# A change to a kernel

A Trainium2 kernel in Tile for eight cores. Each change is traced through the code before it is run; then its result is given, and at the end why.

## The inputs

From the reference program:

~~~python
D_MODEL = 2048
BATCH = 1
SEQ = 256
DEPTH = 1
ATTN_WIDTH = D_MODEL // 2
RWKV_WIDTH = D_MODEL - ATTN_WIDTH
ATTN_HEAD_DIM = 64
ATTN_HEADS = ATTN_WIDTH // (2 * ATTN_HEAD_DIM)
RWKV_HEAD_SIZE = 64
RWKV_HEADS = RWKV_WIDTH // RWKV_HEAD_SIZE
DECAY_LORA = 64
ICLR_LORA = 64
GATE_LORA = 160
D_FF = 5632
Q_BLOCK = 128
LN_EPS = 1e-5
ATTN_NORM_EPS = 1e-5
GN_EPS = 64e-5
ATTN_COLS = 3 * ATTN_WIDTH
RWKV_COLS = 3 * RWKV_WIDTH + DECAY_LORA + ICLR_LORA + GATE_LORA
IN_COLS = ATTN_COLS + RWKV_COLS
kernel_name = "hymba_diffattn_rwkv7_macaron_deepnorm"
~~~

The reference program's inputs, by name, type and shape, before any split over the cores:

~~~text
x: bfloat16 [1, 256, 2048]
ffn1_w_gate: bfloat16 [1, 2048, 5632]
ffn1_w_up: bfloat16 [1, 2048, 5632]
ffn1_w_down: bfloat16 [1, 5632, 2048]
ln1_g: bfloat16 [1, 2048]
ln1_b: bfloat16 [1, 2048]
w_in: bfloat16 [1, 2048, 6432]
lambda_q1: bfloat16 [1, 64]
lambda_k1: bfloat16 [1, 64]
lambda_q2: bfloat16 [1, 64]
lambda_k2: bfloat16 [1, 64]
attn_norm_g: bfloat16 [1, 128]
rwkv_mu: bfloat16 [1, 3360]
rwkv_w0: bfloat16 [1, 1024]
rwkv_w2: bfloat16 [1, 64, 1024]
rwkv_a0: bfloat16 [1, 1024]
rwkv_a2: bfloat16 [1, 64, 1024]
rwkv_g2: bfloat16 [1, 160, 1024]
rwkv_k_k: bfloat16 [1, 1024]
rwkv_k_a: bfloat16 [1, 1024]
rwkv_r_k: bfloat16 [1, 16, 64]
rwkv_gn_g: bfloat16 [1, 1024]
rwkv_gn_b: bfloat16 [1, 1024]
w_out: bfloat16 [1, 2048, 2048]
ln2_g: bfloat16 [1, 2048]
ln2_b: bfloat16 [1, 2048]
ffn2_w_gate: bfloat16 [1, 2048, 5632]
ffn2_w_up: bfloat16 [1, 2048, 5632]
ffn2_w_down: bfloat16 [1, 5632, 2048]
ln3_g: bfloat16 [1, 2048]
ln3_b: bfloat16 [1, 2048]
~~~

## The kernel

This version passes the check below. Parts that the changes do not touch are left out, as marked.

~~~python
import numpy as np
import ml_dtypes
import concourse.bass as bass
from concourse import mybir
DEBUG = None
GROUPS = [list(range(8))]
BF = mybir.dt.bfloat16
F32 = mybir.dt.float32
ACTF = mybir.ActivationFunctionType
ALU = mybir.AluOpType
AX = mybir.AxisListType
ALPHA = 2.0 ** 0.25
# ... lines 13 to 17 left out
def input_shard_spec():
    spec = {}
    for n in ("ffn1", "ffn2"):
        spec[n + "_w_gate"] = (None, None, ALL)
        spec[n + "_w_up"] = (None, None, ALL)
        spec[n + "_w_down"] = (None, ALL, None)
    for n in ("w0", "a0", "k_k", "k_a", "gn_g", "gn_b", "r_k"):
        spec["rwkv_" + n] = (None, ALL) if n != "r_k" else (None, ALL, None)
    for n in ("w2", "a2", "g2"):
        spec["rwkv_" + n] = (None, None, ALL)
    return spec
def _consts():
    i = np.arange(128)
    same = (i[:, None] // 64) == (i[None, :] // 64)
    c = {}
    c["ident"] = np.eye(128)
    c["blkones"] = same.astype(float)
    c["blkind"] = (i[:, None] // 64 == np.arange(2)[None, :]).astype(float)
    strict = same & (i[:, None] < i[None, :])
    incl = same & (i[:, None] <= i[None, :])
    c["maskk"] = np.concatenate([strict, incl], 1).astype(float)
    c["maskb"] = np.concatenate([-1.0 * strict, 1.0 * incl], 1)
    c["maskx"] = -1.0 * (same & (i[:, None] > i[None, :]))
    c["reset"] = np.broadcast_to((i[None, :] % 64 != 0), (128, 128)).astype(float)
    names, off, cols = {}, 0, []
    for k, v in c.items():
        names[k] = (off, v.shape[1])
        off += v.shape[1]
        cols.append(v)
    return names, np.concatenate(cols, 1).astype(ml_dtypes.bfloat16)
def _bias_table():
    t = np.zeros((8, 128, 384), np.float64)
    q = np.arange(128)
    k = np.arange(256)
    for h in range(8):
        slope = 2.0 ** (-(h + 1))
        for half, (lo, n) in enumerate(((0, 128), (128, 256))):
            dist = (q[:, None] + 128 * half) - k[None, :n]
            t[h, :, lo:lo + n] = np.where(dist >= 0, -8.0 * slope * dist, -1e30)
    return t.astype(ml_dtypes.bfloat16)
def kernel(tc, ins, outs):
    nc = tc.nc
    V, S, P, T, SY = nc.vector, nc.scalar, nc.gpsimd, nc.tensor, nc.sync
    pid = nc.sync.partition_id()
    out = outs[0]
    def nosync(later, earlier):
        tc.add_manual_dep(later.ins, earlier.ins.name,
                          mybir.DependencyInfo(mybir.DependencyClass.NoSync, mybir.DependencyReason.DATA),
                          reason="order in bank")
    names, carr = _consts()
    cdram = nc.inline_tensor(carr, name="kconsts")
    bdram = nc.inline_tensor(_bias_table(), name="kbias")
    i = np.arange(128)
    adram = nc.inline_tensor(((i[:, None] % 16) == (i[None, :] % 16)).astype(np.float32) / 8.0, name="kavg")
    from contextlib import ExitStack
    with ExitStack() as es:
        cp = es.enter_context(tc.sbuf_pool(name="const", bufs=1))
# ... lines 75 to 108 stand in the diff
        wcol = {}
        for nm, base in (("k", 4096), ("r", 3072), ("v", 5120), ("aq", 0), ("ak", 1024), ("av", 2048)):
            t = wp.tile([128, 16, 128], BF, name="w_" + nm)
            SY.dma_start(out=t[:], in_=win[:, bass.ds(pid * 128 + base, 128)].rearrange("(k p) f -> p k f", p=128))
            wcol[nm] = t
        wo = []
        for j in range(2):
# ... lines 116 to 144 stand in the diff
        V.tensor_scalar(drv[:, 3:4], pc("k_a"), -0.5, 1.0, ALU.mult, ALU.add)
        w0h, a0h, kah, omka = (drv[:, j:j + 1] for j in range(4))
        lora2 = cp.tile([128, 128], BF, name="lora2")
        nc.gpsimd.dma_start(out=lora2[0:64, :], in_=ins["rwkv_w2"][0])
        nc.gpsimd.dma_start(out=lora2[64:128, :], in_=ins["rwkv_a2"][0])
        g2a = cp.tile([128, 128], BF, name="g2a")
        g2b = cp.tile([32, 128], BF, name="g2b")
        nc.gpsimd.dma_start(out=g2a[:], in_=ins["rwkv_g2"][0, 0:128, :])
        nc.gpsimd.dma_start(out=g2b[:], in_=ins["rwkv_g2"][0, 128:160, :])
        gnb = cp.tile([128, 2, 128], BF, name="gnb")
        nc.gpsimd.dma_start(out=gnb[:, 0, :], in_=ins["rwkv_gn_g"][0].partition_broadcast(128))
        nc.gpsimd.dma_start(out=gnb[:, 1, :], in_=ins["rwkv_gn_b"][0].partition_broadcast(128))
        ang = cp.tile([128, 128], BF, name="ang")
        nc.gpsimd.dma_start(out=ang[:], in_=ins["attn_norm_g"][0].partition_broadcast(128))
        ang8 = cp.tile([128, 128], F32, name="ang8")
        V.tensor_scalar(ang8[:], ang[:], 1.0 - LAMBDA_INIT, None, ALU.mult)
# ... lines 161 to 189 stand in the diff
        V.tensor_tensor(lt[:, 1, :], lq[:, 2, :], lq[:, 3, :], ALU.mult)
        ls = cp.tile([128, 2], F32, name="ls")
        V.tensor_reduce(ls[:], lt[:], axis=AX.X, op=ALU.add)
        le = cp.tile([128, 2], F32, name="le")
        S.activation(le[:], ls[:], ACTF.Exp)
# ... lines 195 to 201 stand in the diff
                ps = psum([128, 4, 128], BF, "sm")
                for k in range(4):
                    T.transpose(ps[:, k, :], xtok[h][:, (q * 4 + k) * 128:(q * 4 + k + 1) * 128], C["ident"])
                (V.tensor_copy if h else S.copy)(xT[h][:, q * 4:(q + 1) * 4, :], ps[:])
        evac_flip = [0]
        def evac(o, i_):
            evac_flip[0] ^= 1
            if evac_flip[0]:
                V.tensor_copy(o, i_)
            else:
                S.copy(o, i_)
        def gateup(rhs_of, gu, halves, acc, ks):
            for k in ks:
                wt = gu[k // 2][:, k % 2, :]
                for h in halves:
                    first = {}
                    for m in range(11):
                        b, r = divmod(m, 4)
                        lhsT = wt[:, m * 128:(m + 1) * 128]
                        o = acc[h][b][:, r, :]
                        rhs = rhs_of(k, h)
                        if len(rhs.shape) == 3:
                            o = o.rearrange("p (r t) -> p r t", t=16)
                        mm = T.matmul(o, lhsT, rhs, start=(k == 0 and r == 0), stop=(k == 15), skip_group_check=True)
                        if k == 0:
                            if r == 0:
# ... lines 228 to 235 stand in the diff
            S.activation(sil[64:128, 0:4, :], acc[0][0:64, :, :], ACTF.Silu)
            S.activation(sil[0:64, 1:5, :], acc[0][64:128, :, :], ACTF.Silu)
            S.activation(sil[64:128, 4:6, :], acc[1][0:64, 0:2, :], ACTF.Silu)
            S.activation(sil[0:64, 5, :], acc[1][64:128, 0, :], ACTF.Silu)
            V.tensor_tensor(hT[64:128, 0, :], sil[64:128, 0, :], acc[1][64:128, 1, :], ALU.mult)
            V.tensor_tensor(hT[:, 1:3, :], sil[:, 1:3, :], acc[1][:, 2:4, :], ALU.mult)
            V.tensor_tensor(hT[:, 3:6, :], sil[:, 3:6, :], acc[2][:, 0:3, :], ALU.mult)
            return hT
        def down(hT, wd):
            y = ap.tile([128, 2048], BF, name="y", tag="y", bufs=2)
            for fc in range(4):
                ps = psum([128, 512], F32, "sm")
                for j in range(6):
                    sl = slice(0, 128) if j > 0 else slice(64, 128)
                    T.matmul(ps[:], hT[sl, j, :], wd[j][sl, fc * 512:(fc + 1) * 512], start=(j == 0), stop=(j == 5))
                evac(y[:, fc * 512:(fc + 1) * 512], ps[:])
            return y
        def a2a(y):
            r = ap.tile([128, 8, 256], BF, name="rcv", tag="rcv", bufs=2)
            with tc.collective(replica_groups=GROUPS, shared_outs=[r[:]], sems=1) as cc:
                inc = cc.remote_dma_broadcast_einops(r[:], y[:], remote_sem=cc.sems[0],
                                                     rearrange="R (S t) (c f) -> S (c t) R f", sizes=dict(c=8, t=16))
                cc.wait_inc(cc.sems[0], inc, acquire=[r[:]])
            return r
        def ag(src):
            r = ap.tile([128, 8, 256], BF, name="xall", tag="xall", bufs=2)
            with tc.collective(replica_groups=GROUPS, shared_outs=[r[:]], sems=1) as cc:
# ... lines 263 to 270 stand in the diff
            V.scalar_tensor_tensor(z[:], ps[:], coef, res[:], ALU.mult, ALU.add)
            st = ap.tile([128, 16], F32, name="st", tag="st", bufs=2)
# ... lines 273 to 341 stand in the diff
            pv = psum([128, 128], BF)
            T.transpose(pv[:], vT[:], C["ident"])
            S.copy(vat[:, h, :], pv[:])
        def attn(h):
            nk = 128 * (h + 1)
            boff = 0 if h == 0 else 128
            es_ = ap.tile([128, 2, 256], F32, name="es", tag="es", bufs=1)
            sm = ap.tile([128, 8], F32, name="asm", tag="asm", bufs=2)
            for m in range(2):
                ps = psum([128, 256], F32)
                sl = slice(64 * m, 64 * m + 64)
                T.matmul(ps[:, 0:nk], qk[sl, 0, 128 * h:128 * h + 128], qk[sl, 1, 0:nk], start=True, stop=False)
                T.matmul(ps[:, 0:nk], C["ident"], biast[:, boff:boff + nk], start=False, stop=True)
# ... lines 355 to 363 left out
            pst = psum([128, 2, 128], BF)
# ... lines 365 to 369 left out
            for j in range(h + 1):
                T.matmul(po[:], pT[:, j, :], vat[:, j, :], start=(j == 0), stop=(j == h))
            sq = ap.tile([128, 128], F32, name="asq", tag="asq", bufs=1)
            sn = ap.tile([128, 4], F32, name="asn", tag="asn", bufs=2)
            V.tensor_scalar(sq[:], po[:], 2.0 ** 70, -(2.0 ** 70), ALU.min, ALU.max)
            S.activation(sq[:], sq[:], ACTF.Square, scale=2.0 ** -32, accum_out=sn[:, 0:1])
            V.tensor_scalar(sn[:, 1:2], sn[:, 0:1], 1.0 / 128, ATTN_EPS * 2.0 ** -64, ALU.mult, ALU.add)
            V.tensor_scalar(sn[:, 3:4], sn[:, 0:1], 2.0 ** 64, 2.0 ** -32, ALU.is_lt, ALU.mult)
            P.tensor_tensor(sn[:, 2:3], sn[:, 1:2], mhalf[:, 0:1], ALU.pow)
            V.tensor_tensor(sn[:, 2:3], sn[:, 2:3], sn[:, 3:4], ALU.mult)
            ob = ap.tile([128, 128], BF, name="aob", tag="aob", bufs=1)
            V.scalar_tensor_tensor(ob[:], po[:], sn[:, 2:3], ang8[:], ALU.mult, ALU.mult)
            pst2 = psum([128, 128], BF)
            T.transpose(pst2[:], ob[:], C["ident"])
# ... lines 384 to 399 stand in the diff
            S.activation(lsb[0:64, :], ls0[0:64, :], ACTF.Tanh)
            V.tensor_copy(lsb[64:128, :], ls0[64:128, :])
# ... lines 402 to 450 stand in the diff
            V.tensor_tensor(c2(AR[:, 0, :]), c2(kk[:]), Pt[:, :, 0:64], ALU.mult)
            V.tensor_tensor(c2(AR[:, 1, :]), c2(rf), Pt[:, :, 1:65], ALU.mult)
            Kt = tmp([128, 128], BF, "Kt")
            V.tensor_tensor(Kt[:], km[:], iP[:], ALU.mult)
            Bt = tmp([128, 128], BF, "Bt")
            V.tensor_tensor(Bt[:], bt[:], iP[:], ALU.mult)
            rk = tmp([128, 128], BF, "rk")
            V.scalar_tensor_tensor(rk[:], rf, pc("r_k"), km[:], ALU.mult, ALU.mult)
            KM = tmp([128, 2, 2, 128], BF, "KM")
# ... lines 460 to 477 stand in the diff
            S.copy(V_[:], pst[:, 2, :])
            S.copy(W[:, :, 0, :], pst[:, 3, :].rearrange("p (h k) -> p h k", h=2))
# ... lines 480 to 530 stand in the diff
                T.matmul(psz[:], KBZ[:, c, 0, :], V_[:], start=True, stop=False)
                T.matmul(psz[:], KBZ[:, c, 1, :], U0[:], start=False, stop=False)
                T.matmul(psz[:], GT[:, c, :], zs[c][:], start=False, stop=True)
                zn = ap.tile([128, 128], BF, name="zst", tag="zst", bufs=3)
                V.scalar_tensor_tensor(zn[:], psz[:], Pt[:, c, 64:65], C["blkones"], ALU.mult, ALU.mult)
# ... lines 536 to 542 stand in the diff
                m = T.matmul(py[:, hs(hh)], KM[:, hh, 1, :], V_[:, hs(hh)], start=(hh == 0), stop=False, skip_group_check=True)
                if hh:
                    nosync(m, m0)
                else:
                    m0 = m
                m = T.matmul(py[:, hs(hh)], BM[:, hh, 1, :], U0[:, hs(hh)], start=False, stop=False, skip_group_check=True)
                nosync(m, m0)
            for c in range(2):
                cs = slice(64 * c, 64 * c + 64)
                T.matmul(py[cs, :], QT[:, cs], zs[c][:], start=False, stop=True, skip_group_check=True)
            for hh in range(2):
                V.bn_stats(yst[:, hh, 0:6], py[:, hs(hh)])
                V.bn_aggr(yst[:, hh, 6:8], yst[:, hh, 0:6])
            V.tensor_scalar(yst[:, :, 8:9], yst[:, :, 7:8], GN_EPS, None, ALU.add)
            P.tensor_tensor(yst[:, :, 9:10], yst[:, :, 8:9], mhalf[:].unsqueeze(2), ALU.pow)
            for hh in range(2):
                V.tensor_scalar(yn[:, hs(hh)], py[:, hs(hh)], yst[:, hh, 6:7], yst[:, hh, 9:10], ALU.subtract, ALU.mult)
            V.tensor_tensor(yn[:], yn[:], gnb[:, 0, :], ALU.mult)
# ... lines 561 to 574 stand in the diff
            oT = ap.tile([128, 128], BF, name="oTr", tag="oTr", bufs=2)
            S.copy(oT[:], pst2[:])
            return oT, ob
        def wout(oa, orw):
            y = ap.tile([128, 2048], BF, name="y", tag="y", bufs=2)
            for fc in range(4):
                ps = psum([128, 512], F32, "sm")
                T.matmul(ps[:], oa[:], wo[0][:, fc * 512:(fc + 1) * 512], start=True, stop=False)
                T.matmul(ps[:], orw[:], wo[1][:, fc * 512:(fc + 1) * 512], start=False, stop=True)
                evac(y[:, fc * 512:(fc + 1) * 512], ps[:])
# ... lines 585 to 612 stand in the diff
                nc.sync.dma_start(out=out[0, 128 * h:128 * h + 128, :], in_=src[h][:].rearrange("p r f -> p (r f)"))
        if dbg is None:
            for h in range(2):
                for c in range(8):
                    eng = nc.sync if c % 2 else nc.scalar
                    eng.dma_start(
                        out=out[0, 128 * h:128 * h + 128, c * 256:(c + 1) * 256].rearrange("(r t) f -> t r f", t=16),
                        in_=fin[h][c * 16:(c + 1) * 16, :, :])
~~~

## The check

Each version is built for the chip and then run in the instruction-level simulator with its race detector on. The run must end, and the outputs must be finite and agree with the reference within bounds. A version can fail by a data race, a semaphore race, a deadlock, NaN or inf, wrong values, a read of memory that it has not written, or a refusal by the build. The simulator fills memory that was never written with NaN and refuses most reads of bytes that still belong to an earlier tile. Tile gives a tile its slot at its first write; tiles of one tag take their slots in the order in which the code first writes them, while other ready work may be reordered; a deadlock over slots is found when the kernel is built.

## Change 1, to the kernel above

~~~diff
--- before.py
+++ after.py
@@ -75,34 +75,54 @@
         wp = es.enter_context(tc.sbuf_pool(name="wts", bufs=1))
         ap = es.enter_context(tc.sbuf_pool(name="act", bufs=1))
         pp = es.enter_context(tc.psum_pool(name="ps", bufs=1))
-        def psum(shape, dt=F32, tag="acc"):
-            return pp.tile(shape, dt, name="ps_" + tag, tag=tag, bufs={"acc": 6, "sm": 2}[tag])
-        xtok = [wp.tile([128, 2048], BF, name="xtok", tag="wdn", bufs=8) for _ in range(2)]
+        def psum(shape, dt=F32, tag="sm"):
+            return pp.tile(shape, dt, name="ps_" + tag, tag=tag, bufs=2 if tag == "sm" else 3)
+        HT = ("ffa", "ffb")
+        xtok = [wp.tile([128, 2048], BF, name="xtok", tag="wdn", bufs=6) for _ in range(2)]
         cst = cp.tile([128, carr.shape[1]], BF, name="cst")
         nc.scalar.dma_start(out=cst[:], in_=cdram[:])
         C = {k: cst[:, o:o + n] for k, (o, n) in names.items()}
-        for q in range(4):
+        def load_x(q):
             for h in range(2):
                 SY.dma_start(out=xtok[h][:, q * 512:(q + 1) * 512],
                              in_=ins["x"][0, 128 * h:128 * h + 128, q * 512:(q + 1) * 512])
-        def load_ffn(n):
+        def load_gu(n, hook=None):
             gu = []
             for kk in range(8):
-                t = wp.tile([128, 2, 1408], BF, name="wgu", tag="wgu", bufs=9)
+                if hook and kk % 2 == 0:
+                    hook(kk // 2)
+                t = wp.tile([128, 2, 1408], BF, name="wgu", tag="wgu", bufs=8)
                 rows = slice(kk * 256, kk * 256 + 256)
                 SY.dma_start(out=t[:, :, 0:704], in_=ins[n + "_w_gate"][0, rows, :].rearrange("(k p) f -> p k f", p=128))
                 SY.dma_start(out=t[:, :, 704:1408], in_=ins[n + "_w_up"][0, rows, :].rearrange("(k p) f -> p k f", p=128))
                 gu.append(t)
-            wd = []
-            for j in range(6):
-                t = wp.tile([128, 2048], BF, name="wdn", tag="wdn", bufs=8)
-                if j > 0:
-                    SY.dma_start(out=t[:], in_=ins[n + "_w_down"][0, j * 128 - 64:j * 128 + 64, :])
-                else:
-                    SY.dma_start(out=t[64:128, :], in_=ins[n + "_w_down"][0, 0:64, :])
-                wd.append(t)
-            return gu, wd
-        w1 = load_ffn("ffn1")
+            return gu
+        def load_dn(n):
+            wd = [wp.tile([128, 2048], BF, name="wdn", tag="wdn", bufs=6) for _ in range(6)]
+            for f in range(2):
+                fs = slice(1024 * f, 1024 * f + 1024)
+                for j in range(6):
+                    if j > 0:
+                        SY.dma_start(out=wd[j][:, fs], in_=ins[n + "_w_down"][0, j * 128 - 64:j * 128 + 64, fs])
+                    else:
+                        SY.dma_start(out=wd[j][64:128, fs], in_=ins[n + "_w_down"][0, 0:64, fs])
+            return wd
+        gu1 = load_gu("ffn1", load_x)
+        wd1 = load_dn("ffn1")
+        lngb = []
+        for n in (1, 2, 3):
+            t = cp.tile([128, 2, 256], BF, name=f"ln{n}")
+            for j, s in enumerate("gb"):
+                nc.gpsimd.dma_start(
+                    out=t[:, j, :],
+                    in_=ins[f"ln{n}_{s}"][0].rearrange("(c f) -> c f", c=8).unsqueeze(1).to_broadcast([8, 16, 256]))
+            lngb.append(t)
+        xown = cp.tile([128, 2, 256], BF, name="xown")
+        for h in range(2):
+            SY.dma_start(out=xown[:, h, :],
+                         in_=ins["x"][0, bass.ds(pid * 16 + 128 * h, 16), :].rearrange("t (c f) -> c t f", c=8))
+        biast = cp.tile([128, 384], BF, name="biast")
+        SY.dma_start(out=biast[:], in_=bdram[bass.ds(pid, 1), :, :].rearrange("o p f -> p (o f)"))
         win = ins["w_in"][0]
         wl = wp.tile([128, 16, 288], BF, name="wl")
         SY.dma_start(out=wl[:], in_=win[:, 6144:6432].rearrange("(k p) f -> p k f", p=128))
@@ -116,29 +136,30 @@
             t = wp.tile([128, 2048], BF, name=f"wo{j}")
             SY.dma_start(out=t[:], in_=ins["w_out"][0, bass.ds(pid * 128 + 1024 * j, 128), :])
             wo.append(t)
-        prb = cp.tile([128, 12], BF, name="prb")
-        V.memset(prb[:], 0.0)
+        prow = cp.tile([16, 128], BF, name="prow")
+        V.memset(prow[:], 0.0)
         cols = {}
-        def pcol(nm, src, n=128):
+        def prows(names_, src, eng=nc.gpsimd):
             j = len(cols)
-            nc.gpsimd.dma_start(out=prb[0:n, j:j + 1], in_=src.unsqueeze(1))
-            cols[nm] = j
-        pcol("w0", ins["rwkv_w0"][0])
-        pcol("a0", ins["rwkv_a0"][0])
-        pcol("k_k", ins["rwkv_k_k"][0])
-        pcol("k_a", ins["rwkv_k_a"][0])
-        pcol("r_k", ins["rwkv_r_k"][0].flatten())
-        pcol("mu_wa", ins["rwkv_mu"][0, 3072:3200])
-        pcol("mu_g0", ins["rwkv_mu"][0, 3200:3328])
-        pcol("mu_g1", ins["rwkv_mu"][0, 3328:3360], 32)
-        for nm, b in (("mu_r", 0), ("mu_k", 1024), ("mu_v", 2048)):
-            j = len(cols)
-            SY.dma_start(out=prb[:, j:j + 1], in_=ins["rwkv_mu"][0, bass.ds(pid * 128 + b, 128)].unsqueeze(1))
-            cols[nm] = j
-        prm = cp.tile([128, 12], F32, name="prm")
-        V.tensor_copy(prm[:], prb[:])
+            for n_, nm in enumerate(names_):
+                cols[nm] = j + n_
+            eng.dma_start(out=prow[j:j + len(names_), 0:src.shape[-1]], in_=src)
+        mu = ins["rwkv_mu"]
+        prows(["mu_r", "mu_k", "mu_v"],
+              mu[0, 0:3072].rearrange("(a f) -> a f", a=3)[:, bass.ds(pid * 128, 128)], SY)
+        prows(["mu_wa", "mu_g0"], mu[0, 3072:3328].rearrange("(a f) -> a f", a=2))
+        prows(["mu_g1"], mu[:, 3328:3360])
+        prows(["w0"], ins["rwkv_w0"][:, :])
+        prows(["a0"], ins["rwkv_a0"][:, :])
+        prows(["k_k"], ins["rwkv_k_k"][:, :])
+        prows(["k_a"], ins["rwkv_k_a"][:, :])
+        prows(["r_k"], ins["rwkv_r_k"][:].rearrange("o h k -> o (h k)"))
+        pst_ = psum([128, 16], BF)
+        T.transpose(pst_[:], prow[:], C["ident"][0:16, 0:16])
+        prm = cp.tile([128, 16], F32, name="prm")
+        V.tensor_copy(prm[:], pst_[:])
+        pc = lambda nm, n=128: prm[0:n, cols[nm]:cols[nm] + 1]
         drv = cp.tile([128, 4], F32, name="drv")
-        pc = lambda nm, n=128: prm[0:n, cols[nm]:cols[nm] + 1]
         V.tensor_scalar(drv[:, 0:1], pc("w0"), 0.5, None, ALU.mult)
         V.tensor_scalar(drv[:, 1:2], pc("a0"), 0.5, None, ALU.mult)
         V.tensor_scalar(drv[:, 2:3], pc("k_a"), 0.5, None, ALU.mult)
@@ -161,29 +182,16 @@
         lq = cp.tile([128, 4, 64], BF, name="lq")
         for j, nm in enumerate(("lambda_q1", "lambda_k1", "lambda_q2", "lambda_k2")):
             nc.gpsimd.dma_start(out=lq[:, j, :], in_=ins[nm][0].partition_broadcast(128))
-        biast = cp.tile([128, 384], BF, name="biast")
-        SY.dma_start(out=biast[:], in_=bdram[bass.ds(pid, 1), :, :].rearrange("o p f -> p (o f)"))
         avg = cp.tile([128, 128], F32, name="avg")
         nc.scalar.dma_start(out=avg[:], in_=adram[:])
-        lngb = []
-        for n in (1, 2, 3):
-            t = cp.tile([128, 2, 256], BF, name=f"ln{n}")
-            for j, s in enumerate("gb"):
-                src = ins[f"ln{n}_{s}"][0].rearrange("(c f) -> c f", c=8)
-                for c in range(8):
-                    nc.gpsimd.dma_start(out=t[c * 16:(c + 1) * 16, j, :], in_=src[c].partition_broadcast(16))
-            lngb.append(t)
-        xown = cp.tile([128, 2, 256], BF, name="xown")
-        for h in range(2):
-            for c in range(8):
-                SY.dma_start(out=xown[c * 16:(c + 1) * 16, h, :],
-                             in_=ins["x"][0, bass.ds(pid * 16 + 128 * h, 16), c * 256:(c + 1) * 256])
         mhalf = cp.tile([128, 2], F32, name="mhalf")
         V.memset(mhalf[:], -0.5)
+        ident32 = cp.tile([128, 128], F32, name="ident32")
+        V.tensor_copy(ident32[:], C["ident"])
         resid = []
         for h in range(2):
             t = ap.tile([128, 256], F32, name="resid", tag="resid", bufs=4)
-            P.tensor_scalar(t[:], xown[:, h, :], ALPHA, None, ALU.mult)
+            V.tensor_scalar(t[:], xown[:, h, :], ALPHA, None, ALU.mult)
             resid.append(t)
         lt = cp.tile([128, 2, 64], F32, name="lt")
         V.tensor_tensor(lt[:, 0, :], lq[:, 0, :], lq[:, 1, :], ALU.mult)
@@ -195,7 +203,8 @@
         nlam = cp.tile([128, 1], F32, name="nlam")
         V.tensor_tensor(nlam[:], le[:, 1:2], le[:, 0:1], ALU.subtract)
         V.tensor_scalar(nlam[:], nlam[:], -LAMBDA_INIT, None, ALU.add)
-        w2_ = load_ffn("ffn2")
+        gu2 = load_gu("ffn2")
+        wd2 = load_dn("ffn2")
         xT = [ap.tile([128, 16, 128], BF, name="xT", tag="xall", bufs=2) for _ in range(2)]
         for q in range(4):
             for h in range(2):
@@ -228,8 +237,13 @@
                                 first[b] = mm
                             else:
                                 nosync(mm, first[b])
-        def new_acc():
-            return [psum([128, 4, 128]) for _ in range(3)]
+        def evac2(e, o, i_):
+            if e:
+                V.tensor_copy(o, i_)
+            else:
+                S.copy(o, i_)
+        def new_acc(h):
+            return [psum([128, 4, 128], F32, HT[h]) for _ in range(3)]
         def swiglu_h(acc):
             sil = ap.tile([128, 6, 128], F32, name="sil", tag="sil", bufs=1)
             hT = ap.tile([128, 6, 128], BF, name="hT", tag="hT", bufs=2)
@@ -263,8 +277,8 @@
                 inc = cc.remote_dma_broadcast_einops(r[:], src[:], remote_sem=cc.sems[0], repeat="R p f -> S p R f")
                 cc.wait_inc(cc.sems[0], inc, acquire=[r[:]])
             return r
-        def ln(r, res, coef, gb, last=False):
-            ps = psum([128, 256], F32, "sm")
+        def ln(r, res, coef, gb, tg, last=False):
+            ps = psum([128, 256], F32, tg)
             for s in range(8):
                 T.matmul(ps[:], C["ident"], r[:, s, :], start=(s == 0), stop=(s == 7))
             z = ap.tile([128, 256], F32, name="z", tag="z", bufs=2)
@@ -273,69 +287,70 @@
             V.bn_stats(st[:, 0:6], z[:])
             V.bn_aggr(st[:, 6:8], st[:, 0:6])
             V.scalar_tensor_tensor(st[:, 7:8], st[:, 6:7], st[:, 6:7], st[:, 7:8], ALU.mult, ALU.add)
-            ps2 = psum([128, 2], F32, "sm")
+            ps2 = psum([128, 2], F32, tg)
             T.matmul(ps2[:], avg[:], st[:, 6:8], start=True, stop=True)
             V.tensor_copy(st[:, 8:10], ps2[:])
             V.scalar_tensor_tensor(st[:, 10:11], st[:, 8:9], st[:, 8:9], st[:, 9:10], ALU.mult, ALU.subtract)
             V.tensor_scalar(st[:, 11:12], st[:, 10:11], -1.0, LN_EPS, ALU.mult, ALU.add)
             P.tensor_tensor(st[:, 12:13], st[:, 11:12], mhalf[:, 0:1], ALU.pow)
-            V.tensor_scalar(z[:], z[:], st[:, 8:9], st[:, 12:13], ALU.subtract, ALU.mult)
-            V.tensor_tensor(z[:], z[:], gb[:, 0, :], ALU.mult)
+            V.scalar_tensor_tensor(z[:], z[:], st[:, 8:9], gb[:, 0, :], ALU.subtract, ALU.mult)
             xb = ap.tile([128, 256], BF, name="xb", tag="xb", bufs=2)
-            V.tensor_tensor(xb[:], z[:], gb[:, 1, :], ALU.add)
+            V.scalar_tensor_tensor(xb[:], z[:], st[:, 12:13], gb[:, 1, :], ALU.mult, ALU.add)
             if last:
                 return ag(xb), None
             rs = ap.tile([128, 256], F32, name="resid", tag="resid", bufs=4)
-            P.tensor_tensor(rs[:], z[:], gb[:, 1, :], ALU.add)
-            P.tensor_scalar(rs[:], rs[:], ALPHA, None, ALU.mult)
-            pst = psum([128, 2, 128], BF, "sm")
+            pst = psum([128, 2, 128], BF, tg)
             for j in range(2):
                 T.transpose(pst[:, j, :], xb[:, j * 128:(j + 1) * 128], C["ident"])
             xt = ap.tile([128, 256], BF, name="xt", tag="xt", bufs=2)
             S.copy(xt[:], pst[:].rearrange("p a b -> p (a b)"))
-            return ag(xt), rs
+            xa = ag(xt)
+            V.scalar_tensor_tensor(rs[:], z[:], st[:, 12:13], gb[:, 1, :], ALU.mult, ALU.add)
+            V.tensor_scalar(rs[:], rs[:], ALPHA, None, ALU.mult)
+            return xa, rs
         def xall_ap(xa, k):
             c, j = divmod(k, 2)
             return xa[:, :, j * 128 + c * 16:j * 128 + c * 16 + 16]
-        accA, accB = new_acc(), new_acc()
+        acc = {0: new_acc(0), 1: new_acc(1)}
         rhs1 = lambda k, h: xT[h][:, k, :]
-        acc = {0: accA, 1: accB}
-        gateup(rhs1, w1[0], (0, 1), acc, range(0, 12))
-        gateup(rhs1, w1[0], (0,), acc, range(12, 16))
-        rA = a2a(down(swiglu_h(accA), w1[1]))
-        gateup(rhs1, w1[0], (1,), acc, range(12, 16))
-        xa0, res0 = ln(rA, resid[0], 0.5, lngb[0])
-        rB = a2a(down(swiglu_h(accB), w1[1]))
-        xa1, res1 = ln(rB, resid[1], 0.5, lngb[0])
+        gateup(rhs1, gu1, (0, 1), acc, range(0, 12))
+        gateup(rhs1, gu1, (0,), acc, range(12, 16))
+        rA = a2a(down(swiglu_h(acc[0]), wd1))
+        xa0, res0 = ln(rA, resid[0], 0.5, lngb[0], HT[0])
+        gateup(rhs1, gu1, (1,), acc, range(12, 16))
+        rB = a2a(down(swiglu_h(acc[1]), wd1))
+        xa1, res1 = ln(rB, resid[1], 0.5, lngb[0], HT[1])
         lraw = ap.tile([128, 3, 257], F32, name="lraw")
         raw = ap.tile([128, 3, 257], F32, name="raw")
         V.memset(lraw[:, :, 0:1], 0.0)
         V.memset(raw[:, :, 0:1], 0.0)
         qk = ap.tile([128, 2, 256], BF, name="qk")
         vat = ap.tile([128, 2, 128], BF, name="vat")
-        KBZ = ap.tile([128, 2, 2, 128], BF, name="KBZ")
-        P.memset(KBZ[:], 0.0)
+        KBZs = [ap.tile([128, 2, 2, 128], BF, name=f"KBZ{h}") for h in range(2)]
+        for t in KBZs:
+            P.memset(t[:], 0.0)
         Z0 = ap.tile([128, 128], BF, name="zst", tag="zst", bufs=3)
         V.memset(Z0[:], 0.0)
         state = [Z0]
-        def proj(h, xa):
-            def mm16(o, w_of):
-                for k in range(16):
-                    T.matmul(o.rearrange("p (r t) -> p r t", t=16), w_of(k), xall_ap(xa, k), start=(k == 0), stop=(k == 15))
+        def mm16(xa, o, w_of):
+            for k in range(16):
+                T.matmul(o.rearrange("p (r t) -> p r t", t=16), w_of(k), xall_ap(xa, k), start=(k == 0), stop=(k == 15))
+        def proj_rw(h, xa):
             tsl = slice(1 + 128 * h, 129 + 128 * h)
-            b0 = psum([128, 3, 128])
-            b1 = psum([128, 3, 128])
+            b0 = psum([128, 3, 128], F32, HT[h])
+            b1 = psum([128, 3, 128], F32, HT[h])
             for j, (lo, n) in enumerate(((0, 128), (128, 128), (256, 32))):
-                mm16(b0[0:n, j, :], lambda k: wl[:, k, lo:lo + n])
+                mm16(xa, b0[0:n, j, :], lambda k: wl[:, k, lo:lo + n])
             V.tensor_copy(lraw[:, 0:2, tsl], b0[:, 0:2, :])
             V.tensor_copy(lraw[0:32, 2, tsl], b0[0:32, 2, :])
             for j, nm in enumerate("krv"):
-                mm16(b1[:, j, :], lambda k: wcol[nm][:, k, :])
+                mm16(xa, b1[:, j, :], lambda k: wcol[nm][:, k, :])
             S.copy(raw[:, :, tsl], b1[:])
-            b2 = psum([128, 3, 128])
-            mm16(b2[:, 0, :], lambda k: wcol["aq"][:, k, :])
-            mm16(b2[:, 1, :], lambda k: wcol["ak"][:, k, :])
-            mm16(b2[:, 2, :], lambda k: wcol["av"][:, k, :])
+        def proj_at(h, xa):
+            b2 = psum([128, 3, 128], F32)
+            mm16(xa, b2[:, 0, :], lambda k: wcol["aq"][:, k, :])
+            mm16(xa, b2[:, 1, :], lambda k: wcol["ak"][:, k, :])
+            mm16(xa, b2[:, 2, :], lambda k: wcol["av"][:, k, :])
             S.copy(qk[:, :, 128 * h:128 * h + 128], b2[:, 0:2, :])
             vT = ap.tile([128, 128], BF, name="vT", tag="vT", bufs=1)
             V.tensor_copy(vT[:], b2[:, 2, :])
@@ -384,16 +399,20 @@
             oT = ap.tile([128, 128], BF, name="oT", tag="oTa", bufs=2)
             S.copy(oT[:], pst2[:])
             return oT, ob
+        psum_ = psum
+        bc2 = lambda nm: C[nm].unsqueeze(1).to_broadcast([128, 2, C[nm].shape[1]])
         def rwkv(h):
-            tmp = lambda shape, dt, nm, bufs=1: ap.tile(shape, dt, name=nm, tag="rw_" + nm, bufs=bufs)
+            tmp = lambda shape, dt, nm, bufs=2: ap.tile(shape, dt, name=nm, tag="rw_" + nm, bufs=bufs)
+            psum = lambda shape, dt: psum_(shape, dt, HT[h])
+            KBZ = KBZs[h]
             cur = slice(1 + 128 * h, 129 + 128 * h)
             prv = slice(128 * h, 128 + 128 * h)
-            ld = tmp([128, 3, 128], F32, "ld")
+            ld = tmp([128, 3, 128], F32, "ld", 1)
             V.tensor_tensor(ld[:, 0:2, :], lraw[:, 0:2, prv], lraw[:, 0:2, cur], ALU.subtract)
             V.tensor_tensor(ld[0:32, 2, :], lraw[0:32, 2, prv], lraw[0:32, 2, cur], ALU.subtract)
             lsb = tmp([128, 128], BF, "lsb")
-            lsg = tmp([128, 2, 128], F32, "lsg")
-            ls0 = tmp([128, 128], F32, "ls0")
+            lsg = tmp([128, 2, 128], F32, "lsg", 1)
+            ls0 = tmp([128, 128], F32, "ls0", 1)
             V.scalar_tensor_tensor(ls0[:], ld[:, 0, :], pc("mu_wa"), lraw[:, 0, cur], ALU.mult, ALU.add)
             V.scalar_tensor_tensor(lsg[:, 0, :], ld[:, 1, :], pc("mu_g0"), lraw[:, 1, cur], ALU.mult, ALU.add)
             V.scalar_tensor_tensor(lsg[0:32, 1, :], ld[0:32, 2, :], pc("mu_g1", 32), lraw[0:32, 2, cur], ALU.mult, ALU.add)
@@ -402,49 +421,53 @@
             sg = tmp([128, 2, 128], BF, "sg")
             S.activation(lsg[:, 0, :], lsg[:, 0, :], ACTF.Tanh, scale=0.5)
             S.activation(lsg[0:32, 1, :], lsg[0:32, 1, :], ACTF.Tanh, scale=0.5)
-            P.tensor_scalar(sg[:, 0, :], lsg[:, 0, :], 0.5, 0.5, ALU.mult, ALU.add)
-            P.tensor_scalar(sg[0:32, 1, :], lsg[0:32, 1, :], 0.5, 0.5, ALU.mult, ALU.add)
-            d = tmp([128, 3, 128], F32, "d")
+            V.tensor_scalar(sg[:, 0, :], lsg[:, 0, :], 0.5, 0.5, ALU.mult, ALU.add)
+            V.tensor_scalar(sg[0:32, 1, :], lsg[0:32, 1, :], 0.5, 0.5, ALU.mult, ALU.add)
+            d = tmp([128, 3, 128], F32, "d", 1)
             V.tensor_tensor(d[:], raw[:, :, prv], raw[:, :, cur], ALU.subtract)
             krv = tmp([128, 3, 128], F32, "krv")
             for j, nm in enumerate(("mu_k", "mu_r", "mu_v")):
                 V.scalar_tensor_tensor(krv[:, j, :], d[:, j, :], pc(nm), raw[:, j, cur], ALU.mult, ALU.add)
             kf, rf, vf = (krv[:, j, :] for j in range(3))
             vb = tmp([128, 128], BF, "vb")
-            P.tensor_copy(vb[:], vf)
+            S.copy(vb[:], vf)
             pw = psum([128, 128], F32)
             T.matmul(pw[:], lora2[0:64, :], lsb[0:64, :], start=True, stop=True)
             pa = psum([128, 128], F32)
             T.matmul(pa[:], lora2[64:128, :], lsb[64:128, :], start=True, stop=True)
-            thw = tmp([128, 128], F32, "thw")
+            thw = tmp([128, 128], F32, "thw", 1)
             S.activation(thw[:], pw[:], ACTF.Tanh, bias=w0h, scale=0.5)
             tha = tmp([128, 128], F32, "tha")
             S.activation(tha[:], pa[:], ACTF.Tanh, bias=a0h, scale=0.5)
-            lw = tmp([128, 128], F32, "lw")
+            lw = tmp([128, 128], F32, "lw", 1)
             cf = -0.5 * float(np.exp(-0.5))
             V.tensor_scalar(lw[:], thw[:], cf, cf, ALU.mult, ALU.add)
-            cum = tmp([128, 128], F32, "cum")
+            cum = tmp([128, 128], F32, "cum", 1)
             V.tensor_tensor_scan(cum[:], C["reset"], lw[:], 0.0, ALU.mult, ALU.add)
             Pt = tmp([128, 2, 65], F32, "Pt")
-            P.memset(Pt[:, :, 0:1], 1.0)
+            V.memset(Pt[:, :, 0:1], 1.0)
             S.activation(Pt[:, :, 1:65], cum[:].rearrange("p (c t) -> p c t", c=2), ACTF.Exp)
             iP = tmp([128, 128], F32, "iP")
             S.activation(iP[:], cum[:], ACTF.Exp, scale=-1.0)
             kk = tmp([128, 128], F32, "kk")
             V.tensor_scalar(kk[:], kf, pc("k_k"), None, ALU.mult)
-            kk2 = tmp([128, 128], BF, "kk2")
+            kk2 = tmp([128, 128], BF, "kk2", 1)
             S.activation(kk2[:], kk[:], ACTF.Square)
-            pn = psum([128, 128], F32)
-            T.matmul(pn[:], C["blkones"], kk2[:], start=True, stop=True)
-            rn = tmp([128, 128], F32, "rn")
-            V.tensor_scalar(rn[:], pn[:], 1e-24, None, ALU.max)
-            P.tensor_tensor(rn[:], rn[:], mhalf[:, 0:1].to_broadcast([128, 128]), ALU.pow)
+            pn = psum([128, 2], F32)
+            T.matmul(pn[:], kk2[:], C["blkind"], start=True, stop=True)
+            rt = tmp([128, 4], F32, "rt")
+            V.tensor_scalar(rt[:, 0:2], pn[:], 1e-24, None, ALU.max)
+            P.tensor_tensor(rt[:, 2:4], rt[:, 0:2], mhalf[:], ALU.pow)
+            rtb = tmp([128, 2, 64], F32, "rtb", 1)
+            V.tensor_copy(rtb[:], rt[:, 2:4].unsqueeze(2).to_broadcast([128, 2, 64]))
+            rn = psum([128, 128], F32)
+            T.matmul(rn[:], rtb[:].rearrange("p h k -> p (h k)"), ident32[:], start=True, stop=True)
             V.tensor_tensor(kk[:], kk[:], rn[:], ALU.mult)
             km = tmp([128, 128], F32, "km")
             V.tensor_scalar(km[:], tha[:], kah, omka, ALU.mult, ALU.add)
             V.tensor_tensor(km[:], km[:], kf, ALU.mult)
             bt = tmp([128, 128], F32, "bt")
-            P.tensor_scalar(bt[:], tha[:], 0.5, 0.5, ALU.mult, ALU.add)
+            V.tensor_scalar(bt[:], tha[:], 0.5, 0.5, ALU.mult, ALU.add)
             V.tensor_tensor(bt[:], bt[:], kk[:], ALU.mult)
             AR = tmp([128, 2, 128], BF, "AR")
             c2 = lambda a: a.rearrange("p (c t) -> p c t", c=2)
@@ -460,18 +483,20 @@
             BM = tmp([128, 2, 2, 128], BF, "BM")
             XM = tmp([128, 2, 128], BF, "XM")
             hs = lambda hh: slice(64 * hh, 64 * hh + 64)
-            for hh in range(2):
-                psk = psum([128, 256], F32)
-                T.matmul(psk[:], Kt[hs(hh), :], AR[hs(hh), :, :].rearrange("p a t -> p (a t)"), start=True, stop=True)
-                V.tensor_tensor(KM[:, hh, :, :].rearrange("p a t -> p (a t)"), psk[:], C["maskk"], ALU.mult)
-                psb = psum([128, 256], F32)
-                T.matmul(psb[:], Bt[hs(hh), :], AR[hs(hh), :, :].rearrange("p a t -> p (a t)"), start=True, stop=True)
-                V.tensor_tensor(BM[:, hh, :, :].rearrange("p a t -> p (a t)"), psb[:], C["maskb"], ALU.mult)
-                psx = psum([128, 128], F32)
-                T.matmul(psx[:], AR[hs(hh), 0, :], Bt[hs(hh), :], start=True, stop=True)
-                V.tensor_tensor(XM[:, hh, :], psx[:], C["maskx"], ALU.mult)
+            arv = lambda hh: AR[hs(hh), :, :].rearrange("p a t -> p (a t)")
+            psb = psum([128, 2, 256], F32)
+            psx = psum([128, 2, 128], F32)
+            psk = psum([128, 2, 256], F32)
+            for hh in range(2):
+                T.matmul(psb[:, hh, :], Bt[hs(hh), :], arv(hh), start=True, stop=True)
+                T.matmul(psx[:, hh, :], AR[hs(hh), 0, :], Bt[hs(hh), :], start=True, stop=True)
+            V.tensor_tensor(BM[:].rearrange("p h a t -> p h (a t)"), psb[:], bc2("maskb"), ALU.mult)
+            V.tensor_tensor(XM[:], psx[:], bc2("maskx"), ALU.mult)
+            for hh in range(2):
+                T.matmul(psk[:, hh, :], Kt[hs(hh), :], arv(hh), start=True, stop=True)
+            V.tensor_tensor(KM[:].rearrange("p h a t -> p h (a t)"), psk[:], bc2("maskk"), ALU.mult)
             V_ = tmp([128, 128], BF, "Vt")
-            W = tmp([128, 2, 2, 64], BF, "W", 2)
+            W = tmp([128, 2, 2, 64], BF, "W", 3)
             pst = psum([128, 4, 128], BF)
             for j, a in enumerate((Kt[:], Bt[:], vb[:], AR[:, 0, :])):
                 T.transpose(pst[:, j, :], a, C["ident"])
@@ -480,51 +505,53 @@
             for c in range(2):
                 rs_ = slice(64 * c, 64 * c + 64)
                 S.copy(KBZ[rs_, c, :, :], pst[rs_, 0:2, :])
-            for hh in range(2):
-                pl = psum([128, 64], F32)
-                T.matmul(pl[:], KM[:, hh, 0, :], V_[:, hs(hh)], start=True, stop=True)
-                S.copy(W[:, hh, 1, :], pl[:])
+            pl = psum([128, 2, 64], F32)
+            for hh in range(2):
+                T.matmul(pl[:, hh, :], KM[:, hh, 0, :], V_[:, hs(hh)], start=True, stop=True)
+            S.copy(W[:, :, 1, :], pl[:])
             X = [XM[:, hh, :] for hh in range(2)]
             XT = [BM[:, hh, 0, :] for hh in range(2)]
             U0 = tmp([128, 128], BF, "U0")
             WA = tmp([128, 128], BF, "WA")
             for st_ in range(6):
                 last = st_ == 5
-                Wn = tmp([128, 2, 2, 64], BF, "W", 2)
-                nX, nXT = [], []
+                pq = None
+                if not last:
+                    pq = psum([128, 2, 2, 128], F32)
+                    sq = tmp([128, 2, 2, 128], BF, "sq")
+                    nX, nXT = [], []
+                    for hh in range(2):
+                        if st_ < 4:
+                            T.matmul(pq[:, hh, 0, :], XT[hh], X[hh], start=True, stop=True)
+                        T.matmul(pq[:, hh, 1, :], X[hh], XT[hh], start=True, stop=True)
+                        o = slice(0 if st_ < 4 else 1, 2)
+                        evac2(hh, sq[:, hh, o, :], pq[:, hh, o, :])
+                        nX.append(sq[:, hh, 0, :])
+                        nXT.append(sq[:, hh, 1, :])
+                pw_ = psum([128, 2, 2, 64], F32)
                 for hh in range(2):
-                    pw_ = psum([128, 128], F32)
                     wv = W[:, hh, :, :].rearrange("p a k -> p (a k)")
-                    T.matmul(pw_[:], C["ident"], wv, start=True, stop=False)
-                    T.matmul(pw_[:], XT[hh], wv, start=False, stop=True)
-                    if last:
-                        V.tensor_copy(WA[:, hs(hh)], pw_[:, 0:64])
-                        V.tensor_scalar(U0[:, hs(hh)], pw_[:, 64:128], -1.0, None, ALU.mult)
-                    else:
-                        V.tensor_copy(Wn[:, hh, :, :].rearrange("p a k -> p (a k)"), pw_[:])
-                        pq = psum([128, 2, 128], F32)
-                        if st_ < 4:
-                            T.matmul(pq[:, 0, :], XT[hh], X[hh], start=True, stop=True)
-                        T.matmul(pq[:, 1, :], X[hh], XT[hh], start=True, stop=True)
-                        sq = tmp([128, 2, 128], BF, f"sq{hh}", 2)
-                        if st_ < 4:
-                            S.copy(sq[:], pq[:])
-                        else:
-                            S.copy(sq[:, 1, :], pq[:, 1, :])
-                        nX.append(sq[:, 0, :])
-                        nXT.append(sq[:, 1, :])
-                W = Wn
-                X, XT = nX, nXT
+                    po_ = pw_[:, hh, :, :].rearrange("p a k -> p (a k)")
+                    T.matmul(po_, C["ident"], wv, start=True, stop=False)
+                    T.matmul(po_, XT[hh], wv, start=False, stop=True)
+                if last:
+                    S.copy(WA[:].rearrange("p (h k) -> p h k", h=2), pw_[:, :, 0, :])
+                    V.tensor_scalar(U0[:].rearrange("p (h k) -> p h k", h=2), pw_[:, :, 1, :], -1.0, None, ALU.mult)
+                else:
+                    Wn = tmp([128, 2, 2, 64], BF, "W", 3)
+                    evac2(st_ % 2, Wn[:], pw_[:])
+                    W = Wn
+                    X, XT = nX, nXT
             QT = tmp([128, 128], BF, "QT")
             psq = psum([128, 128], F32)
             for hh in range(2):
                 T.matmul(psq[hs(hh), :], WA[:, hs(hh)], BM[:, hh, 1, :], start=True, stop=True)
             V.tensor_tensor(QT[:], AR[:, 1, :], psq[:], ALU.subtract)
             GT = tmp([128, 2, 128], BF, "GT")
+            psg = psum([128, 2, 128], F32)
             for c in range(2):
-                psg = psum([128, 128], F32)
-                T.matmul(psg[:], WA[:], KBZ[:, c, 1, :], start=True, stop=True)
-                V.tensor_tensor(GT[:, c, :], C["ident"], psg[:], ALU.subtract)
+                T.matmul(psg[:, c, :], WA[:], KBZ[:, c, 1, :], start=True, stop=True)
+            V.tensor_tensor(GT[:], bc2("ident"), psg[:], ALU.subtract)
             zs = [state[0]]
             for c in range(2):
                 psz = psum([128, 128], F32)
@@ -536,7 +563,7 @@
                 zs.append(zn)
             state[0] = zs[2]
             yst = tmp([128, 2, 16], F32, "yst")
-            yn = tmp([128, 128], F32, "yn")
+            yn = tmp([128, 128], F32, "yn", 1)
             py = psum([128, 128], F32)
             m0 = None
             for hh in range(2):
@@ -561,14 +588,14 @@
             V.tensor_tensor(yn[:], yn[:], gnb[:, 1, :], ALU.add)
             pbn = psum([128, 2], F32)
             T.matmul(pbn[:], rk[:], C["blkind"], start=True, stop=True)
-            bon = tmp([128, 2], F32, "bon")
+            bon = tmp([128, 2], F32, "bon", 1)
             V.tensor_copy(bon[:], pbn[:])
             for hh in range(2):
                 V.scalar_tensor_tensor(yn[:, hs(hh)], V_[:, hs(hh)], bon[:, hh:hh + 1], yn[:, hs(hh)], ALU.mult, ALU.add)
             pg = psum([128, 128], F32)
             T.matmul(pg[:], sg[:, 0, :], g2a[:], start=True, stop=False)
             T.matmul(pg[:], sg[0:32, 1, :], g2b[:], start=False, stop=True)
-            ob = tmp([128, 128], BF, "ob")
+            ob = tmp([128, 128], BF, "ob", 1)
             V.tensor_tensor(ob[:], yn[:], pg[:], ALU.mult)
             pst2 = psum([128, 128], BF)
             T.transpose(pst2[:], ob[:], C["ident"])
@@ -585,28 +612,34 @@
             return y
         dbg = DEBUG
         xas, ress = [xa0, xa1], [res0, res1]
-        obs = []
-        rr = []
-        for h in range(2):
-            proj(h, xas[h])
-            oTr, obr = rwkv(h)
-            oTa, oba = attn(h)
-            obs.append((oba, obr))
-            y = wout(oTa, oTr)
+        obs = [None, None]
+        x2 = []
+        def dump(h, oba, obr):
             if dbg in ("attn", "rwkv"):
                 o = oba if dbg == "attn" else obr
                 nc.sync.dma_start(out=out[0, 128 * h:128 * h + 128, 0:128], in_=o[:])
-            rr.append(a2a(y))
-        x2 = [ln(rr[h], ress[h], 1.0, lngb[1]) for h in range(2)]
-        acc2 = {0: new_acc(), 1: new_acc()}
+        proj_rw(0, xa0)
+        oTr0, obr0 = rwkv(0)
+        proj_at(0, xa0)
+        oTa0, oba0 = attn(0)
+        proj_rw(1, xa1)
+        proj_at(1, xa1)
+        x2.append(ln(a2a(wout(oTa0, oTr0)), res0, 1.0, lngb[1], HT[0]))
+        oTr1, obr1 = rwkv(1)
+        oTa1, oba1 = attn(1)
+        x2.append(ln(a2a(wout(oTa1, oTr1)), res1, 1.0, lngb[1], HT[1]))
+        dump(0, oba0, obr0)
+        dump(1, oba1, obr1)
         rhs2 = lambda k, h: xall_ap(x2[h][0], k)
         fin = []
-        gateup(rhs2, w2_[0], (0,), acc2, range(16))
-        gateup(rhs2, w2_[0], (1,), acc2, range(16))
-        for h in range(2):
-            r = a2a(down(swiglu_h(acc2[h]), w2_[1]))
-            e, _ = ln(r, x2[h][1], 0.5, lngb[2], last=True)
-            fin.append(e)
+        acc2 = {h: new_acc(h) for h in range(2)}
+        gateup(rhs2, gu2, (0,), acc2, range(16))
+        gateup(rhs2, gu2, (1,), acc2, range(8))
+        rA = a2a(down(swiglu_h(acc2[0]), wd2))
+        fin.append(ln(rA, x2[0][1], 0.5, lngb[2], HT[0], last=True)[0])
+        gateup(rhs2, gu2, (1,), acc2, range(8, 16))
+        rB = a2a(down(swiglu_h(acc2[1]), wd2))
+        fin.append(ln(rB, x2[1][1], 0.5, lngb[2], HT[1], last=True)[0])
         if dbg in ("x1", "x2"):
             src = xas if dbg == "x1" else [x2[0][0], x2[1][0]]
             for h in range(2):
~~~

### Trace

1. Hunks in order.
- `psum`: default tag "sm" with 2 banks, "ffa" and "ffb" with 3 each. `wdn` goes 8 to 6 slots, `wgu` 9 to 8.
- Loads: `load_x` is hooked into `load_gu`; `load_dn` runs in halves; the `lngb`, `xown` and `biast` loads move and merge.
- Parameters: `prow` [16,128] plus a transpose `pst_` replaces column DMAs; `ident32` is new.
- Helpers: `evac2`, `new_acc(h)`, `ln` with tag `tg` and reordered scaling.
- Phase 1: `ln` of half 0 precedes the last gateup of half 1. There are two `KBZ` tiles, and `proj` is split.
- `rwkv`: most temporaries get 2 slots, `psum` uses `HT[h]`, and the norm is a [128,2] pow plus an fp32 matmul. `psb`, `psx`, `psk`, `pl`, `pq`, `pw_` and `psg` each hold both heads or both chunks.
- Driver: halves are interleaved, and gateup 2 is split at k=8.

2. Banks: 2+3+3 = 8. `psb`, `psk` [128,2,256] F32 and `pq` [128,2,2,128] F32 are 2048 bytes, one bank each. `pst` is 1024 bytes. These fit.

3. Does `wdn` with 6 slots lock up? `xtok` takes 2 and `wd1[0..3]` take 4. `wd1[4]` waits for the `xT` transposes. Those share tag "sm" with `pst_`, which is first written earlier and needs the `mu` DMA, listed later on SY. That DMA needs no contested slot and is ready work, so it can be scheduled ahead of `wd1[4]`. Then `pst_`, the transposes and the `xtok` release follow. No cycle is forced.

4. "xall", 2 slots: `xT[0]`, `xT[1]`, then `xa0`. `xa0` needs only `xT[0]` released, after `gateup(..., (0,), ..., range(12, 16))`, which precedes it. `xa1` takes the slot of `xT[1]`, after the half 1 tail. `x2[0]` follows `proj_at(0, xa0)` and `x2[1]` follows `proj_at(1, xa1)`. `fin[0]` takes the slot of `x2[0][0]`, whose 16 steps are done, while half 1 reads `x2[1][0]`. This closes.

5. "ffa" live counts. `acc[0]` holds 3 and all are read by `swiglu_h` before `ln` asks for one. In `rwkv`, `psb`, `psx` and `psk` are 3; `pst` waits for `BM`. Later `py`, `pbn` and `pg` are 3 at most, and each reader precedes the next request. "sm" in `attn` is `ps` twice, then `pst`, `po` and `pst2`, at most 2 live at once. `resid` has 4 slots; the fifth reuses `resid[0]`, consumed by the first `ln`.

6. Parameter rows: 3+2+1+1+1+1+1+1 = 11 of 16. The memset fills the row tile, and `mu_g1` writes columns 0:32 of row 5. The transpose [16,128] to [128,16] uses a 16x16 identity and BF output. `prm` column j is then row j. Every `pc` name is present.

7. `ln` algebra: z = (z - mean)*g, then z*rstd + b. It equals the old value. `rs` applies the same and then ALPHA, and `z` is kept until then.

8. Norm: `kk2` as lhsT against `blkind` gives [token, head] sums. The pow runs on 2 columns of SBUF, legal for GpSimd. `rtb` [token,128] against `ident32` returns [channel, token], matching `kk`. `V.tensor_tensor(kk[:], kk[:], rn[:], ALU.mult)` has one PSUM input, which is legal.

9. Doubling loop, first trip: `pq` gets X·X and XT·XT, and `sq` is written per head. Trips 0 to 3 fill both entries. Trip 4 fills only entry 1 and evacuates slice 1:2. Trip 5 reads only `XT`. Entry 0 of trip 4 is never read, so no unwritten bytes are used. `W` with 3 slots covers the current and next.

10. Does `pw_` mix groups in one bank? The head 0 pair is `start=True, stop=False` then `stop=True`; head 1 follows. A head 1 start between the two would clear head 0's bits over the bank, as "PSUM — Partial Sum Buffer" in the Trainium skill states. Code order keeps the pairs whole. `XT[0]` comes from the previous trip's early evacuation, while both ident matmuls need `W`, which is made later. The interleaving has no evident opening. All operands there span 128 rows, so no row tiles differ.

11. Do the merged score tiles mix row tiles? Head 0 uses `Kt[hs(0), :]`, partitions 0..63, row tile 0. Head 1 uses `Kt[hs(1), :]`, partitions 64..127, row tile 64. Both are K=64, one tiling mode. The new lines are `for hh in range(2):` / `T.matmul(psk[:, hh, :], Kt[hs(hh), :], arv(hh), start=True, stop=True)`. They are adjacent and write bytes 0..1023 and 1024..2047 of one bank, on all 128 partitions, hence all four quadrants.

12. What orders them? Both are TensorE instructions in one queue, with no semaphore between them, and no reader sits between: `KM` is formed once after both. The Trainium skill's page "TensorE: Matmul & The Clock Gate" says matmuls in different row groups run concurrently, starting about 4 ns apart. With 256 columns each, their output streams overlap. The PSUM page says different row tiles may not access the same bank at the same time, that software must synchronise them, and that two such writes into one bank and quadrant raise the collision error. Tile orders same-bank pairs of two engines but gives two TensorE instructions queue order only, which does not cover row tiles.

13. In the old code `psk = psum([128, 256], F32)` was made inside the `hh` loop, so each row tile had its own bank; so did `pw` and `pa`, which remain separate. `psb` and `psx` now share too, but another matmul stands between their heads. `psk` has nothing between.

14. Remaining places. `psq` and the QT matmuls into `py` use column tiles, disjoint quadrants. `lraw` half 1 writes 129..256 while `rwkv(0)` reads up to 128. `wgu` and `wdn` free 13,824 bytes per partition, and the doubled temporaries, `KBZ` and `ident32` add roughly 13,000, so space does not grow. The `lngb` source is [8,16,256] against a 128x256 destination with equal counts; the printed lines do not decide whether a shape check objects.

15. Weighing: slots, values and ordering elsewhere close. The one unclosed place is `psk`, where two concurrent row tiles write one bank with nothing ordering them. It is met on every schedule that keeps the pair adjacent. The expected failure is a PSUM bank conflict reported as a race; the doubt is whether the check models row-tile concurrency.

Verdict before the run: it fails with a data race (chance of passing: 37 in 100).

### Result

The version failed with a data race.

~~~text
concourse.bass_interp.WorkerRaceCondition: Worker process crashed during simulation: 1 (exit code 1), 2 (exit code 1), 3 (exit code 1), 4 (exit code 1), 5 (exit code 1), 6 (exit code 1), 7 (exit code 1), 8 (exit code 1)
Worker 1 raised bass_rust.PsumBankConflict: PSUM bank conflict (core 0): PE WRITE(ps_ffa_1057) and the earlier PE WRITE(ps_ffa_1057) both use PSUM bank 2, partitions 0-31, and nothing orders them: the earlier instruction is PE instruction #1211 and engine PE is only synchronized with PE instructions through #1203. PSUM collision: two Tensor Engine matmuls from different row tiles (stationary operands at SBUF partitions 0 and 64, tiling mode 64x128) write the same PSUM bank quadrant (partitions 0-127 and 0-127) without ordering. The PE array runs different row tiles of one tiling mode concurren [cut]
Prior Instruction I-1060 :  PE Matmult out=[dt.float32@ps_ffa_1057_set:[[512, 128], [1, 256]]] in=[dt.bfloat16@AR_1045_set:[[256, 64], [1, 256]], dt.bfloat16@Bt_1050_set:[[128, 64], [1, 128]]] start_tensor_calc=True stop_tensor_calc=True tile_size=(64, 128) tile_position=(0, 0) ldweights=False  layer=timed_kernel
Current Instruction I-1062 :  PE Matmult out=[dt.float32@ps_ffa_1057_set+256:[[512, 128], [1, 256]]] in=[dt.bfloat16@AR_1045_set+16384:[[256, 64], [1, 256]], dt.bfloat16@Bt_1050_set+8192:[[128, 64], [1, 128]]] start_tensor_calc=True stop_tensor_calc=True tile_size=(64, 128) tile_position=(64, 0) ldweights=False  update:S[PE_88]+=6 layer=timed_kernel
Prior Instruction Traceback:
File "kernel.py", line 622, in kernel
oTr0, obr0 = rwkv(0)
File "kernel.py", line 491, in rwkv
T.matmul(psb[:, hh, :], Bt[hs(hh), :], arv(hh), start=True, stop=True)
~~~

## Trying a fix

Steps 11 and 12 found this fault. I-1060 and I-1062 are the psb matmuls of heads 0 and 1, row tiles 0 and 64, in bank 2. The psx matmul that step 13 counts between them orders nothing. So psb, psx and psk each need one tile per head.

~~~diff
--- before.py
+++ after.py
@@ -485,15 +485,15 @@
             hs = lambda hh: slice(64 * hh, 64 * hh + 64)
             arv = lambda hh: AR[hs(hh), :, :].rearrange("p a t -> p (a t)")
-            psb = psum([128, 2, 256], F32)
-            psx = psum([128, 2, 128], F32)
-            psk = psum([128, 2, 256], F32)
-            for hh in range(2):
-                T.matmul(psb[:, hh, :], Bt[hs(hh), :], arv(hh), start=True, stop=True)
-                T.matmul(psx[:, hh, :], AR[hs(hh), 0, :], Bt[hs(hh), :], start=True, stop=True)
-            V.tensor_tensor(BM[:].rearrange("p h a t -> p h (a t)"), psb[:], bc2("maskb"), ALU.mult)
-            V.tensor_tensor(XM[:], psx[:], bc2("maskx"), ALU.mult)
-            for hh in range(2):
-                T.matmul(psk[:, hh, :], Kt[hs(hh), :], arv(hh), start=True, stop=True)
-            V.tensor_tensor(KM[:].rearrange("p h a t -> p h (a t)"), psk[:], bc2("maskk"), ALU.mult)
+            for hh in range(2):
+                psb = psum([128, 256], F32)
+                T.matmul(psb[:], Bt[hs(hh), :], arv(hh), start=True, stop=True)
+                psx = psum([128, 128], F32)
+                T.matmul(psx[:], AR[hs(hh), 0, :], Bt[hs(hh), :], start=True, stop=True)
+                V.tensor_tensor(BM[:, hh, :, :].rearrange("p a t -> p (a t)"), psb[:], C["maskb"], ALU.mult)
+                V.tensor_tensor(XM[:, hh, :], psx[:], C["maskx"], ALU.mult)
+            for hh in range(2):
+                psk = psum([128, 256], F32)
+                T.matmul(psk[:], Kt[hs(hh), :], arv(hh), start=True, stop=True)
+                V.tensor_tensor(KM[:, hh, :, :].rearrange("p a t -> p (a t)"), psk[:], C["maskk"], ALU.mult)
             V_ = tmp([128, 128], BF, "Vt")
             W = tmp([128, 2, 2, 64], BF, "W", 3)
~~~

Live tiles never share a bank, and a reused slot waits for the Vector read of its previous tile, so both row tiles are ordered wherever they meet. Six score tiles rotate through three slots; each reader needs no later tile, so no deadlock arises. SBUF space is unchanged. The remaining doubt is a hidden fault further on, such as interleaved accumulation groups in pw_ or an ordering fault between the halves. Chance of passing: 73 in 100.

The patched version passed the check.

The run confirms that one score tile per head closes the race, though on the simulator only, not on a chip. The patch cures the fault. It gives up one part of the change: the merged `psb`, `psx` and `psk`, with one mask multiply for both heads. No single tile's split was tested alone. The forecast's "the Vector read of its previous tile" is too narrow: `pw` and `pa`, earlier tiles of that tag, are read by `S.activation`.

## Why change 1 failed

The deciding rule stands in the message and in the Trainium skill's page "PSUM — Partial Sum Buffer": different row tiles may not access one bank at the same time, and software must order them. Tile adds nothing to queue order between two TensorE instructions that write one tile with no reader between them. Before the change, `psum` was called inside the head loop, so each row tile had its own bank. A chip is at risk too: the skill measured error 1004 at four or more fp32 columns per matmul, and the adjacent `psk` matmuls have 256 each. The `psb` pair is just as unordered, but how far its writes overlap on a chip, with a `psx` matmul between, was not measured.

The trace in hindsight. Steps 11 and 12 decided it: two row tiles, one bank, queue order only.

Step 15 is false in "The one unclosed place is `psk`". `psb` and `psx` carry the same fault, and the message names `psb`. Step 13 noted that `psb` and `psx` share a bank too, but set them apart because "another matmul stands between their heads". That matmul adds no wait.

Step 5 rested on left-out lines of `attn` for its count of "sm" tiles. Step 14 left the `lngb` shape open, and step 3 argued that no cycle over `wdn` is forced. The build reached simulation, which settles both for the build. Step 10 saw no opening for interleaved groups in `pw_`; the patched version keeps those lines and passed. The doubt whether the check models concurrent row tiles is settled: it does.

To carry over. When per-head PSUM tiles are merged into one bank, compare the start partitions of the stationary operands. If they lie in different row tiles of one tiling mode and write the same quadrants, TensorE queue order does not separate them, even with a matmul to another bank between.
